# Short-convolution and gate projections moved to split high/low float32r products, with SBUF placement of the normalised activations and slot tables rearranged

A Trainium2 kernel in raw Bass, reviewed for correctness before it was run.

## The reference

~~~python
import jax, jax.numpy as jnp
from jax import lax
import numpy as np
D_MODEL = 1024
BATCH = 1
SEQ = 1024
DEPTH = 1
N_META = 16
CHUNK = 128
HGRN_HEADS = 4
HGRN_HEAD_DIM = 128
HGRN_WIDTH = HGRN_HEADS * HGRN_HEAD_DIM
CONV_GROUPS = 4
CONV_WIDTH_CH = 512
CONV_K = 3
MIX_WIDTH = HGRN_WIDTH + CONV_WIDTH_CH
IN_PROJ_WIDTH = 4 * HGRN_WIDTH + 3 * CONV_WIDTH_CH
N_EXPERTS = 64
TOP_K = 8
EXPERT_FF = 256
SHARED_FF = 256
ROUTED_SCALE = 2.5
EXPERT_BLOCK = 128
EPS = 1e-6
kernel_name = 'hymba_hgrn2_shortconv_moe'
def rmsnorm(x, g):
    xf = x.astype(jnp.float32)
    y = xf * lax.rsqrt(jnp.mean(xf * xf, axis=-1, keepdims=True) + EPS)
    return (y * g.astype(jnp.float32)).astype(x.dtype)
def group_rmsnorm(x, g, n_groups):
    shp = x.shape
    xf = x.astype(jnp.float32).reshape(shp[:-1] + (n_groups, shp[-1] // n_groups))
    y = xf * lax.rsqrt(jnp.mean(xf * xf, axis=-1, keepdims=True) + EPS)
    return (y.reshape(shp) * g.astype(jnp.float32)).astype(x.dtype)
def hgrn2_mixer(q, f_pre, i_val, g_out, lb, norm_g):
    bsz, t_len, _ = q.shape
    lb = lb.astype(jnp.float32)
    z = f_pre.astype(jnp.float32)
    log_f = jnp.log(lb + (1.0 - lb) * jax.nn.sigmoid(z))
    k = (1.0 - lb) * jax.nn.sigmoid(-z)
    pad = CHUNK - N_META
    def to_chunks(a):
        a = jnp.pad(a.astype(jnp.float32), ((0, 0), (pad, 0), (0, 0)))
        n = a.shape[1] // CHUNK
        return a.reshape(bsz, n, CHUNK, HGRN_HEADS, HGRN_HEAD_DIM).transpose(1, 0, 3, 2, 4)
    qc, kc, vc, lfc = to_chunks(q), to_chunks(k), to_chunks(i_val), to_chunks(log_f)
    causal = jnp.tril(jnp.ones((CHUNK, CHUNK), dtype=bool))
    def step(state, inp):
        qb, kb, vb, lfb = inp
        b = jnp.cumsum(lfb, axis=2)
        diff = b[:, :, :, None, :] - b[:, :, None, :, :]
        decay = jnp.exp(jnp.where(causal[:, :, None], diff, -jnp.inf))
        scores = jnp.einsum('bhtd,bhsd,bhtsd->bhts', qb, kb, decay)
        o = (jnp.einsum('bhts,bhsv->bhtv', scores, vb)
             + jnp.einsum('bhtd,bhdv->bhtv', qb * jnp.exp(b), state))
        b_last = b[:, :, -1:, :]
        state = (jnp.exp(b_last[:, :, 0, :])[..., None] * state
                 + jnp.einsum('bhsd,bhsv->bhdv', kb * jnp.exp(b_last - b), vb))
        return state, o
    s0 = jnp.zeros((bsz, HGRN_HEADS, HGRN_HEAD_DIM, HGRN_HEAD_DIM), jnp.float32)
    _, o = lax.scan(step, s0, (qc, kc, vc, lfc))
    n = o.shape[0]
    o = o.transpose(1, 0, 3, 2, 4).reshape(bsz, n * CHUNK, HGRN_WIDTH)[:, pad:]
    o = group_rmsnorm(o, norm_g, HGRN_HEADS) * jax.nn.silu(g_out.astype(jnp.float32))
    return o.astype(q.dtype)
def short_conv_mixer(b_gate, c_gate, v, conv_w, norm_g):
    u = c_gate * v
    y = lax.conv_general_dilated(
        u, conv_w[:, None, :].astype(u.dtype), window_strides=(1,),
        padding=[(CONV_K - 1, 0)], dimension_numbers=('NWC', 'WIO', 'NWC'),
        feature_group_count=CONV_WIDTH_CH)
    return group_rmsnorm(b_gate * y, norm_g, CONV_GROUPS)
def swiglu(x, w_gate, w_up, w_down):
    return (jax.nn.silu(x @ w_gate) * (x @ w_up)) @ w_down
def moe_ffn(xn, w_router, router_bias, w_gate_e, w_up_e, w_down_e, w_gate_s, w_up_s, w_down_s):
    bsz, t_len, d = xn.shape
    xt = xn.reshape(-1, d)
    n_tok = xt.shape[0]
    scores = jax.nn.sigmoid((xt @ w_router).astype(jnp.float32))
    _, top_idx = lax.top_k(scores + router_bias.astype(jnp.float32), TOP_K)
    top_s = jnp.take_along_axis(scores, top_idx, axis=-1)
    gates = top_s / jnp.sum(top_s, axis=-1, keepdims=True) * ROUTED_SCALE
    m = n_tok * TOP_K
    flat_e = top_idx.reshape(-1)
    flat_tok = jnp.repeat(jnp.arange(n_tok, dtype=jnp.int32), TOP_K)
    flat_g = gates.reshape(-1)
    order = jnp.argsort(flat_e, stable=True)
    e_sorted, tok_sorted, g_sorted = flat_e[order], flat_tok[order], flat_g[order]
    counts = jnp.bincount(flat_e, length=N_EXPERTS)
    starts = jnp.cumsum(counts) - counts
    padded = (counts + EXPERT_BLOCK - 1) // EXPERT_BLOCK * EXPERT_BLOCK
    pad_ends = jnp.cumsum(padded)
    pad_starts = pad_ends - padded
    dest = pad_starts[e_sorted] + jnp.arange(m, dtype=jnp.int32) - starts[e_sorted]
    n_blocks = -(-m // EXPERT_BLOCK) + N_EXPERTS
    rows = n_blocks * EXPERT_BLOCK
    src_tok = jnp.zeros((rows,), jnp.int32).at[dest].set(tok_sorted)
    row_gate = jnp.zeros((rows,), jnp.float32).at[dest].set(g_sorted)
    block_expert = jnp.minimum(
        jnp.searchsorted(pad_ends, jnp.arange(n_blocks) * EXPERT_BLOCK, side='right'),
        N_EXPERTS - 1)
    def expert_block(args):
        tok_idx, g, e = args
        xb = xt[tok_idx]
        yb = swiglu(xb, w_gate_e[e], w_up_e[e], w_down_e[e])
        return yb * g[:, None].astype(yb.dtype)
    y_rows = lax.map(expert_block, (src_tok.reshape(n_blocks, EXPERT_BLOCK),
                                    row_gate.reshape(n_blocks, EXPERT_BLOCK),
                                    block_expert))
    routed = jnp.zeros_like(xt).at[src_tok].add(y_rows.reshape(rows, d))
    shared = swiglu(xt, w_gate_s, w_up_s, w_down_s)
    return (routed + shared).reshape(bsz, t_len, d)
def setup_inputs(seed: int = 0) -> dict:
    key = jax.random.key(seed)
    ks = jax.random.split(key, 20)
    nrm = jax.random.normal
    return {
        'x': nrm(ks[0], (BATCH, SEQ, D_MODEL), jnp.float32),
        'meta_tokens': nrm(ks[1], (N_META, D_MODEL), jnp.float32),
        'norm_mix_g': 1.0 + 0.02 * nrm(ks[2], (DEPTH, D_MODEL), jnp.float32),
        'w_in': nrm(ks[3], (DEPTH, D_MODEL, IN_PROJ_WIDTH), jnp.float32) * D_MODEL ** -0.5,
        'lb_table': 0.5 * nrm(ks[4], (DEPTH + 1, HGRN_WIDTH), jnp.float32),
        'hgrn_norm_g': 1.0 + 0.02 * nrm(ks[5], (DEPTH, HGRN_WIDTH), jnp.float32),
        'conv_w': nrm(ks[6], (DEPTH, CONV_K, CONV_WIDTH_CH), jnp.float32) * CONV_K ** -0.5,
        'conv_norm_g': 1.0 + 0.02 * nrm(ks[7], (DEPTH, CONV_WIDTH_CH), jnp.float32),
        'w_out': nrm(ks[8], (DEPTH, MIX_WIDTH, D_MODEL), jnp.float32) * MIX_WIDTH ** -0.5,
        'norm_ffn_g': 1.0 + 0.02 * nrm(ks[9], (DEPTH, D_MODEL), jnp.float32),
        'w_router': nrm(ks[10], (DEPTH, D_MODEL, N_EXPERTS), jnp.float32) * D_MODEL ** -0.5,
        'router_bias': 0.01 * nrm(ks[11], (DEPTH, N_EXPERTS), jnp.float32),
        'w_gate_e': nrm(ks[12], (DEPTH, N_EXPERTS, D_MODEL, EXPERT_FF), jnp.float32) * D_MODEL ** -0.5,
        'w_up_e': nrm(ks[13], (DEPTH, N_EXPERTS, D_MODEL, EXPERT_FF), jnp.float32) * D_MODEL ** -0.5,
        'w_down_e': nrm(ks[14], (DEPTH, N_EXPERTS, EXPERT_FF, D_MODEL), jnp.float32) * EXPERT_FF ** -0.5,
        'w_gate_s': nrm(ks[15], (DEPTH, D_MODEL, SHARED_FF), jnp.float32) * D_MODEL ** -0.5,
        'w_up_s': nrm(ks[16], (DEPTH, D_MODEL, SHARED_FF), jnp.float32) * D_MODEL ** -0.5,
        'w_down_s': nrm(ks[17], (DEPTH, SHARED_FF, D_MODEL), jnp.float32) * SHARED_FF ** -0.5,
        'norm_final_g': 1.0 + 0.02 * nrm(ks[18], (D_MODEL,), jnp.float32),
    }
def reference(x, meta_tokens, norm_mix_g, w_in, lb_table, hgrn_norm_g, conv_w, conv_norm_g,
              w_out, norm_ffn_g, w_router, router_bias, w_gate_e, w_up_e, w_down_e,
              w_gate_s, w_up_s, w_down_s, norm_final_g):
    bsz = x.shape[0]
    meta = jnp.broadcast_to(meta_tokens.astype(x.dtype)[None], (bsz, N_META, D_MODEL))
    h = jnp.concatenate([meta, x], axis=1)
    lower_bounds = jnp.cumsum(jax.nn.softmax(lb_table.astype(jnp.float32), axis=0), axis=0)
    split_at = np.cumsum([HGRN_WIDTH] * 4 + [CONV_WIDTH_CH] * 3)[:-1].tolist()
    for l in range(DEPTH):
        xn = rmsnorm(h, norm_mix_g[l])
        proj = xn @ w_in[l]
        q, f_pre, i_val, g_out, b_gate, c_gate, v = jnp.split(proj, split_at, axis=-1)
        y_hgrn = hgrn2_mixer(q, f_pre, i_val, g_out, lower_bounds[l], hgrn_norm_g[l])
        y_conv = short_conv_mixer(b_gate, c_gate, v, conv_w[l], conv_norm_g[l])
        h = h + jnp.concatenate([y_hgrn, y_conv], axis=-1) @ w_out[l]
        h = h + moe_ffn(rmsnorm(h, norm_ffn_g[l]), w_router[l], router_bias[l],
                        w_gate_e[l], w_up_e[l], w_down_e[l],
                        w_gate_s[l], w_up_s[l], w_down_s[l])
    return rmsnorm(h, norm_final_g)[:, N_META:]
_drawn_inputs = setup_inputs
def setup_inputs(seed=0):
    import zlib
    import numpy as np
    out = dict(_drawn_inputs(seed))
    spreads = {}
    factors = {}
    for name, (base, spread) in spreads.items():
        noise = np.random.default_rng([zlib.crc32(name.encode()), seed]).standard_normal(out[name].shape)
        drawn = base * np.exp(spread * noise) if base else spread * noise
        out[name] = __import__('jax').numpy.asarray(drawn.astype(out[name].dtype))
    for name, factor in factors.items():
        out[name] = (out[name] * factor).astype(out[name].dtype)
    return out
~~~

## The kernel before

This version passed the check below.

Parts that the change does not touch are left out, as marked.

~~~python
import concourse.bass as bass
from concourse import mybir
from contextlib import ExitStack
F32 = mybir.dt.float32
F32R = mybir.dt.float32r
I32 = mybir.dt.int32
ALU = mybir.AluOpType
ACT = mybir.ActivationFunctionType
P = 128
D = 1024
KT = D // P
T = 1024
TT = T // P
META = 16
ALL = META + T
HEADS = 4
HW = HEADS * P
E_N = 64
TOPK = 8
FF = 256
EPS = 1e-6
LEVELS = [64, 32, 16, 8, 4, 2, 1]
CAP = 168
CAP1 = CAP - P
ITEMS = E_N + (T * TOPK) // CAP + 3
MORE = -(-T // CAP) - 1
ROUTED_SCALE = 2.5
COL_Q, COL_F, COL_I, COL_GB, COL_CV = 0, HW, 2 * HW, 3 * HW, 5 * HW
Z_LOW = -80.0
# ... lines 30 to 44 left out
def shared(nc, tensors):
    with ExitStack() as ctx:
        return [ctx.enter_context(nc.sbuf_tensor(name, shape, F32R)) for name, shape in tensors]
def setup(nc, ctx, ins, K):
    def sb(name, shape, dt=F32):
        return ctx.enter_context(nc.sbuf_tensor(name, shape, dt))
    K.ident = sb("ident", [P, P])
    K.ones = sb("ones", [P, P])
    K.idx = [sb("idx0", [P, ITEMS], I32), sb("idx1", [CAP1, ITEMS], I32)]
    K.gate = [sb("gate0", [P, ITEMS]), sb("gate1", [CAP1, ITEMS])]
    K.expert = sb("expert", [1, ITEMS], I32)
    K.pairs = sb("pairs", [1, 1], I32)
    K.eps = sb("eps", [P, 1])
    cv = 2 * HEADS * ALL
    K.XHP, K.WQ = shared(nc, (("xT_high", [P, cv]), ("wq_parts", [P, 2, D])))
    K.XH = K.XHP[:, 0:KT * T].rearrange("p (t n) -> p t n", t=KT)
    K.place = sb("place", [P, 2 * 3 * KT * FF])
    K.WR = [[K.place[:, (3 * i + k) * KT * FF:(3 * i + k + 1) * KT * FF] for k in range(3)] for i in range(2)]
def phase_norm(nc, ins, K):
    x = ins["x"].rearrange("b (j p) n -> p (b j) n", p=P)
    with ExitStack() as ctx:
        def sb(name, shape, dt=F32):
            return ctx.enter_context(nc.sbuf_tensor(name, shape, dt))
        xt = sb("xt", [P, TT + 1, D])
        junk = [sb(f"junk{i}", [P, D]) for i in range(2)]
        ss = sb("ss", [P, TT + 1])
        rstd = sb("rstd", [P, TT + 1])
        xs = [sb(f"xs{i}", [P, D]) for i in range(2)]
        gmix = sb("gmix", [P, KT])
        pt = [ctx.enter_context(nc.psum_tensor(f"pt{i}", [P, 4, P], F32)) for i in range(4)]
        sem = lambda n: ctx.enter_context(nc.semaphore(n))
        s_x = [sem(f"x_in{j}") for j in range(4)]
        s_m = sem("meta_in")
        s_g = sem("gmix_in")
        s_c = sem("consts_set")
# ... lines 80 to 85 left out
        s_tr = sem("x_transposed")
        s_ev, s_hi, s_lo = sem("xT_stored"), sem("xT_high"), sem("xT_low")
        block = ctx.enter_context(nc.Block())
        order = [TT] + list(range(TT))
        @block.sync
        def _(sp):
            sp.dma_start(xt[0:META, TT, :], ins["meta_tokens"]).then_inc(s_m, 16)
            for j in range(TT):
# ... lines 94 to 96 left out
                if j == 0:
                    sp.dma_start(gmix[:, :], ins["norm_mix_g"].rearrange("l (p t) -> p (l t)", t=KT)).then_inc(s_g, 16)
            sp.dma_start(K.wi[:, :, :], ins["w_in"].rearrange("l (p t) n -> p (l t) n", t=KT)[:, :, COL_I:COL_I + HW]).then_inc(s_wi, 16)
            sp.wait_ge(s_wi, 16)
        @block.gpsimd
# ... lines 102 to 109 left out
        def _(act):
            act.wait_ge(s_c, 3)
            def root(c):
                j = order[c]
                n = META if j == TT else P
                if j == TT:
                    act.wait_ge(s_m, 16)
                else:
                    act.wait_ge(s_x[j % 4], 16 * (j // 4 + 1))
                if c >= 2:
                    act.wait_ge(s_ss, c - 1)
                act.activation(junk[c % 2][0:n, :], xt[0:n, j, :], ACT.Square,
                               accum_out=ss[0:n, j:j + 1]).then_inc(s_ss, 1)
                act.wait_ge(s_ss, c + 1)
                act.activation(rstd[0:n, j:j + 1], ss[0:n, j:j + 1], ACT.Sqrt, bias=K.eps[0:n, 0:1], scale=1.0 / D).then_inc(s_rt, 1)
            def high(c):
                act.wait_ge(s_ev, c + 1)
                cols = slice((c - 1) * P, c * P)
                act.activation(K.XH[:, :, cols], K.xT[:, :, META + cols.start:META + cols.stop], ACT.Copy).then_inc(s_hi, 1)
            root(0)
            for c, j in enumerate(order):
                if c < TT:
                    root(c + 1)
                n = META if j == TT else P
                act.wait_ge(s_rs, c + 1)
                if c >= 2:
                    act.wait_ge(s_tr, c - 1)
                act.activation(xs[c % 2][0:n, :], xt[0:n, j, :], ACT.Copy, scale=rstd[0:n, j:j + 1]).then_inc(s_xs, 1)
                if c >= 2:
                    high(c - 1)
            high(TT)
        @block.vector
        def _(dve):
            def recip(c):
                j = order[c]
                n = META if j == TT else P
                dve.wait_ge(s_rt, c + 1)
                dve.reciprocal(rstd[0:n, j:j + 1], rstd[0:n, j:j + 1]).then_inc(s_rs, 1)
            def low(c):
                dve.wait_ge(s_hi, c)
                cols = slice((c - 1) * P, c * P)
                dve.tensor_tensor(K.XL[:, :, cols], K.xT[:, :, META + cols.start:META + cols.stop],
                                  K.XH[:, :, cols].bitcast(F32), ALU.subtract).then_inc(s_lo, 1)
            recip(0)
            dve.wait_ge(s_g, 16)
            for c, j in enumerate(order):
                if c < TT:
                    recip(c + 1)
                n = META if j == TT else P
                col = 0 if j == TT else META + j * P
                dve.wait_ge(s_tr, c + 1)
                for half in range(2):
                    last = dve.tensor_tensor(K.xT[:, 4 * half:4 * half + 4, col:col + n],
                                             pt[2 * (c % 2) + half][:, :, 0:n],
                                             bcast(gmix[:, 4 * half:4 * half + 4], n), ALU.mult)
                last.then_inc(s_ev, 1)
                if c >= 2:
                    low(c - 1)
            low(TT)
        @block.tensor
        def _(pe):
            pe.wait_ge(s_c, 3)
            for c, j in enumerate(order):
                n = META if j == TT else P
                pe.wait_ge(s_xs, c + 1)
                if c >= 2:
# ... lines 176 to 180 left out
def phase_mix(nc, ctx_out, ins, K):
    w_in = ins["w_in"].rearrange("l (p t) n -> p (l t) n", t=KT)
    def keep(name, shape, dt=F32):
        return ctx_out.enter_context(nc.sbuf_tensor(name, shape, dt))
    (WI1,) = shared(nc, (("wi_low", [P, KT, HW]),))
    K.QO = keep("QO", [P, HEADS, T])
    K.CV = K.place[:, 0:2 * HEADS * ALL].rearrange("p (c t) -> p c t", t=ALL)
    K.ng = keep("ng", [P, 2, HEADS])
    with ExitStack() as ctx:
        def sb(name, shape, dt=F32):
            return ctx.enter_context(nc.sbuf_tensor(name, shape, dt))
        def ps(name, shape):
            return ctx.enter_context(nc.psum_tensor(name, shape, F32))
        sem = lambda n: ctx.enter_context(nc.semaphore(n))
        (WI0,) = shared(nc, (("wi_high", [P, KT, HW]),))
        FP = sb("FP", [P, HEADS, ALL])
        VT = sb("VT", [P, TT, HW])
        VM = sb("VM", [META, HW])
        wi = K.wi
        spare = wi[:, :, :].rearrange("p t n -> p (t n)")
        WI = (WI0, WI1)
        WS = [[m[:, k, :].rearrange("p (t n) -> p t n", t=KT) for k in two] for two, m in (((2, 3), K.WF), ((0, 1), K.WQ))]
        wbuf = [sb(f"wbuf{i}", [P, KT, P])[:, :, :] for i in range(2)] + \
            [spare[:, D * i:D * i + D].rearrange("p (t n) -> p t n", t=KT) for i in range(2)]
        masks = sb("masks", [P, len(LEVELS), HEADS * 64], mybir.dt.int16)
        restart = sb("restart", [P, HEADS, P])
        cw = sb("cw", [P, 3, HEADS])
        names = ("Z", "EZ", "SG", "KK", "BB", "QS", "QE", "DK", "KE", "KTS", "VC", "ST", "SCT")
        placed = (6 * KT * FF - 2 * HEADS * ALL) // HW
        def tile(k, name):
            if k >= placed:
                return sb(name, [P, HEADS, P])
            start = 2 * HEADS * ALL + k * HW
            return K.place[:, start:start + HW].rearrange("p (h t) -> p h t", h=HEADS)
        rest = K.place[:, 2 * HEADS * ALL + placed * HW:]
        term = rest[:, 0:256]
        lbw = rest[:, 256:256 + 5 * HEADS].rearrange("p (k h) -> p k h", h=HEADS)
        lbt = rest[:, 288:288 + 2 * HEADS].rearrange("p (k h) -> p k h", h=HEADS)
        Z, EZ, SG, KK, BB, QS, QE, DK, KE, KTS, VC, ST, SCT = (tile(k, n) for k, n in enumerate(names))
        FV, LF = Z, EZ
        DD, WW = ([spare[:, 2 * D + HW * (2 * k + i):2 * D + HW * (2 * k + i + 1)].rearrange("p (h t) -> p h t", h=HEADS)
                   for i in range(2)] for k in range(2))
        blast = sb("blast", [P, HEADS])
        oml, lb = lbw[:, 3, :], lbw[:, 2, :]
        bank = [ps(f"bank{i}", [P, 512]) for i in range(2)]
        bankm = ps("bankm", [P, 512])
        sc = [ps(f"sc{i}", [P, HEADS * P]) for i in range(2)]
# ... lines 228 to 246 left out
        V_GROUPS = TT + 1
        NI = KT // 2
        @block.sync
        def _(sp):
# ... lines 251 to 257 left out
            with sp.Fori(0, L1) as i:
                for s, col in ((0, COL_F), (1, COL_Q)):
                    sp.wait_ge(s_wfree[s], i + 1)
                    sp.sem_inc(s_t, 1)
                    sp.dma_start(wbuf[s][:, :, :], w_in[:, :, bass.ds(i * P + col, P)]).then_inc(s_w[s], 16)
            with sp.Fori(0, L2) as i:
                for s, col in ((2, COL_CV), (3, COL_GB)):
                    sp.wait_ge(s_wfree[s], i + 1)
                    sp.sem_inc(s_t, 1)
                    sp.dma_start(wbuf[s][:, :, :], w_in[:, :, bass.ds(i * P + col, P)]).then_inc(s_w[s], 16)
        @block.gpsimd
        def _(pool):
# ... lines 270 to 283 left out
            for h in range(HEADS):
                stored = V_GROUPS + 5 * L1 + 5 * (HEADS + h)
                C, V, B = K.CV[:, h, :], K.CV[:, HEADS + h, :], K.GB[:, HEADS + h, :]
                y = V[:, META:ALL]
                half = T // 2
                for k in range(2):
                    pool.wait_ge(s_out, stored + 2 + k)
                    u = slice(META - 2 if k == 0 else META + half, META + half * (k + 1))
                    step(pool.tensor_tensor(C[:, u], C[:, u], V[:, u], ALU.mult))
# ... lines 293 to 299 left out
                for k in range(2):
                    tokens = slice(k * half, k * half + half)
                    pool.wait_ge(s_out, stored + 4 + k)
                    step(pool.tensor_tensor(y[:, tokens], y[:, tokens], B[:, tokens], ALU.mult))
        @block.tensor
        def _(pe):
            def group(out, n, lhs, rhs):
                for t in range(KT):
                    last = pe.matmul(out, lhs(t), rhs(t), start=(t == 0), stop=(t == KT - 1))
                last.then_inc(s_mm, 1)
            def products(out, lhs, rhs, t):
                pe.matmul(out, lhs[0], rhs[0], start=(t == 0), stop=False)
                pe.matmul(out, lhs[0], rhs[1], start=False, stop=False)
                return pe.matmul(out, lhs[1], rhs[0], start=False, stop=(t == KT - 1))
            for j in range(V_GROUPS):
                if j >= 2:
                    pe.wait_ge(s_out, j - 1)
                if j == TT:
                    group(bank[j % 2][0:META, :], META, lambda t: K.xT[:, t, 0:META], lambda t: wi[:, t, :])
                    break
                for t in range(KT):
                    if j == 0 and t % 2 == 0:
                        pe.wait_ge(s_wsl, t // 2 + 1)
                    last = products(bank[j % 2][:, :], [x[:, t, j * P:j * P + P] for x in (K.XH, K.XL)],
                                    [w[:, t, :] for w in WI], t)
                last.then_inc(s_mm, 1)
            def project(s, b, base):
                cols = slice(512 * b, 512 * b + 512)
                pe.wait_ge(s_out, base - 1)
                for t in range(KT):
                    last = products(bank[b][:, :], [w[:, t, :] for w in WS[s]], [x[:, t, cols] for x in (K.XH, K.XL)], t)
                last.then_inc(s_mm, 1)
            def project_meta(s, base):
                pe.wait_ge(s_out, base - 1)
                group(bankm[:, 0:META], META, lambda t: wbuf[s][:, t, :], lambda t: K.xT[:, t, 0:META])
            pe.wait_ge(s_mm, V_GROUPS)
            for s in range(4):
                pe.sem_inc(s_wfree[s], 1)
            with pe.Fori(0, L1) as i:
                base = i * 5 + V_GROUPS
                pe.wait_ge(s_w[0], i * 16 + 16)
                project_meta(0, base)
                pe.wait_ge(s_wsl, i * 2 + (NI + 1))
                project(0, 0, base + 1)
                project(0, 1, base + 2)
                pe.sem_inc(s_t, 1)
                pe.wait_ge(s_mm, base + 3)
                pe.sem_inc(s_wfree[0], 1)
                pe.wait_ge(s_wsl, i * 2 + (NI + 2))
                project(1, 0, base + 3)
                project(1, 1, base + 4)
                pe.wait_ge(s_mm, base + 5)
                pe.sem_inc(s_wfree[1], 1)
            pe.wait_ge(s_ke, 1)
# ... lines 354 to 360 left out
            with pe.Fori(0, L2) as i:
                base = i * 5 + V_GROUPS + 5 * L1
                NS = len(LEVELS) + 1
                def level(l):
# ... lines 365 to 369 left out
                    else:
# ... lines 371 to 373 left out
                        W = WW[l % 2]
                        for h in range(HEADS):
                            late = W[:, h, :].rearrange("p (b z r) -> p b z r", z=2, r=half)[:, :, 1, :]
                            last = pe.matmul(sc[l % 2][:, h * 64:(h + 1) * 64], W[:, h, :], late, start=True, stop=True)
                    last.then_inc(s_s, 1)
                def pieces():
                    for s, blk, k in ((2, 0, 1), (2, 1, 2), (3, 0, 3), (3, 1, 4)):
                        pe.wait_ge(s_out, base + k - 1)
                        if (s, blk) == (3, 0):
                            pe.wait_ge(s_w[3], i * 16 + 16)
                        cols = slice(META + 512 * blk, META + 512 * blk + 512)
                        for t in range(KT):
                            last = pe.matmul(bank[blk][:, :], wbuf[s][:, t, :], K.xT[:, t, cols], start=(t == 0), stop=(t == KT - 1))
                            if t == KT - 1:
                                last.then_inc(s_mm, 1)
                            yield
                rest = pieces()
                def project_some(n):
                    for _ in range(n):
                        next(rest)
                pe.wait_ge(s_w[2], i * 16 + 16)
                project_meta(2, base)
                project_some(3)
                level(0)
                project_some(5)
                level(1)
                project_some(3)
                level(2)
# ... lines 402 to 404 left out
                level(4)
                pe.wait_ge(s_mm, base + 3)
                pe.sem_inc(s_wfree[2], 1)
                project_some(3)
# ... lines 409 to 421 left out
                last.then_inc(s_st, 1)
                pe.wait_ge(s_mm, base + 5)
                pe.sem_inc(s_wfree[3], 1)
                pe.wait_ge(s_p, i * NS + NS + 1)
# ... lines 426 to 431 left out
        def _(act):
            for k in range(NI):
                pair = slice(2 * k, 2 * k + 2)
                act.activation(WI[0][:, pair, :], wi[:, pair, :], ACT.Copy).then_inc(s_wsh, 1)
            for j in range(V_GROUPS):
                act.wait_ge(s_mm, j + 1)
                if j < TT:
                    act.copy(VT[:, j, :], bank[j % 2][:, :]).then_inc(s_out, 1)
                else:
                    act.copy(VM[:, :], bank[j % 2][0:META, :]).then_inc(s_out, 1)
            act.wait_ge(s_lbx, 1)
            act.activation(lbw[:, 0:2, :], lbw[:, 0:2, :], ACT.Exp).then_inc(s_lbe, 1)
            def store(base, k, out, src):
                act.wait_ge(s_mm, base + k)
                act.sem_inc(s_t, 1)
                act.copy(out, src).then_inc(s_out, 1)
            with act.Fori(0, L1) as i:
                base = i * 5 + V_GROUPS
                for s in range(2):
                    act.wait_ge(s_w[s], i * 16 + 16)
                    act.sem_inc(s_t, 1)
                    act.activation(WS[s][0], wbuf[s], ACT.Copy).then_inc(s_wsh, 1)
                store(base, 1, FP[:, bass.ds(i, 1), 0:META], bankm[:, 0:META])
                store(base, 2, FP[:, bass.ds(i, 1), META:META + 512], bank[0][:, :])
                store(base, 3, FP[:, bass.ds(i, 1), META + 512:ALL], bank[1][:, :])
                store(base, 4, K.QO[:, bass.ds(i, 1), 0:512], bank[0][:, :])
                store(base, 5, K.QO[:, bass.ds(i, 1), 512:T], bank[1][:, :])
            def exp_z(n, turn):
                act.wait_ge(s_zz, turn)
                act.activation(EZ[:, :, 0:n], Z[:, :, 0:n], ACT.Exp, scale=-1.0).then_inc(s_ez, 1)
            def log_f(n, turn):
                act.wait_ge(s_fv, turn)
                act.activation(LF[:, :, 0:n], FV[:, :, 0:n], ACT.Ln).then_inc(s_lf, 1)
            exp_z(META, 1)
            log_f(META, 1)
            act.wait_ge(s_de, 1)
            act.activation(DK[:, :, 0:META], DK[:, :, 0:META], ACT.Exp).then_inc(s_ee, 1)
            act.wait_ge(s_kt, 1)
            act.copy(KTS[0:META, :, :], kt_ps[0:META, :, :]).then_inc(s_kts, 1)
            exp_z(P, 2)
            log_f(P, 2)
            def turn(i, ahead):
                base = i * 5 + V_GROUPS + 5 * L1
                def decays(l):
                    act.wait_ge(s_dd, i * len(LEVELS) + l + 1)
                    if l >= 2:
                        act.wait_ge(s_s, i * (len(LEVELS) + 1) + l)
                    act.activation(WW[(l + 1) % 2][:, :, :], DD[l % 2][:, :, :], ACT.Exp).then_inc(s_ww0, 1)
                act.wait_ge(s_oev, i + 1)
                act.sem_inc(s_t, 1)
                act.copy(QS[:, :, :], K.QO[:, :, bass.ds(i * P, P)]).then_inc(s_cp, 1)
                act.copy(VC[:, :, :].rearrange("p h v -> p (h v)"), VT[:, bass.ds(i, 1), :]).then_inc(s_cp, 1)
                store(base, 1, K.CV[:, bass.ds(i, 1), 0:META], bankm[:, 0:META])
                decays(0)
                act.wait_ge(s_de, i + 2)
                act.activation(DK[:, :, :], DK[:, :, :], ACT.Exp)
                act.activation(QE[:, :, :], BB[:, :, :], ACT.Exp).then_inc(s_ee, 1)
                decays(1)
                store(base, 2, K.CV[:, bass.ds(i, 1), META:META + 512], bank[0][:, :])
                decays(2)
                decays(3)
                if ahead:
                    exp_z(P, i + 3)
                decays(4)
                store(base, 3, K.CV[:, bass.ds(i, 1), META + 512:ALL], bank[1][:, :])
                decays(5)
                decays(6)
                store(base, 4, K.GB[:, bass.ds(i, 1), 0:512], bank[0][:, :])
                act.wait_ge(s_kt, i + 2)
                act.copy(KTS[:, :, :], kt_ps[:, :, :]).then_inc(s_kts, 1)
                if ahead:
                    log_f(P, i + 3)
                store(base, 5, K.GB[:, bass.ds(i, 1), 512:T], bank[1][:, :])
                act.wait_ge(s_o, i + 1)
                act.sem_inc(s_t, 1)
                act.copy(K.QO[:, :, bass.ds(i * P, P)], o_ps[:, :, :]).then_inc(s_oev, 1)
            with act.Fori(0, L2 - 1) as i:
                turn(i, True)
            turn(L2 - 1, False)
        @block.vector
        def _(dve):
            step = Chain(dve, s_d)
            tt, ts, stt = nc.vector.tensor_tensor, nc.vector.tensor_scalar, nc.vector.scalar_tensor_tensor
            for k in range(NI):
                pair = slice(2 * k, 2 * k + 2)
                dve.wait_ge(s_wsh, k + 1)
                tt(WI[1][:, pair, :], wi[:, pair, :], WI[0][:, pair, :].bitcast(F32), ALU.subtract).then_inc(s_wsl, 1)
            dve.wait_ge(s_lb, 16)
            step(tt(lbw[:, 4, :], lbt[:, 0, :], lbt[:, 1, :], ALU.max))
            tt(lbw[:, 0, :], lbt[:, 0, :], lbw[:, 4, :], ALU.subtract)
            tt(lbw[:, 1, :], lbt[:, 1, :], lbw[:, 4, :], ALU.subtract).then_inc(s_lbx, 1)
            dve.wait_ge(s_lbe, 1)
            step(tt(lbw[:, 4, :], lbw[:, 0, :], lbw[:, 1, :], ALU.add))
# ... lines 525 to 530 left out
            def sigmoid(n, turn):
                dve.wait_ge(s_ez, turn)
                step(ts(SG[:, :, 0:n], EZ[:, :, 0:n], 1.0, None, ALU.add))
                step(nc.vector.reciprocal(SG[:, :, 0:n], SG[:, :, 0:n]))
            def gate(n):
                step(tt(FV[:, :, 0:n], SG[:, :, 0:n], bcast(oml, n), ALU.mult))
                step(tt(SG[:, :, 0:n], EZ[:, :, 0:n], SG[:, :, 0:n], ALU.mult))
# ... lines 538 to 551 left out
            with dve.Fori(0, L1) as i:
                for s in range(2):
                    dve.wait_ge(s_wsh, i * 2 + (NI + s + 1))
                    dve.sem_inc(s_t, 1)
                    tt(WS[s][1], wbuf[s], WS[s][0].bitcast(F32), ALU.subtract).then_inc(s_wsl, 1)
            dve.wait_ge(s_out, V_GROUPS + 5 * L1)
            dve.wait_ge(s_cst, 1 + len(LEVELS))
            clamp(META, FP[:, :, 0:META])
            sigmoid(META, 1)
            gate(META)
            sums(META, 1)
            end_log(META)
# ... lines 564 to 567 left out
            sigmoid(P, 2)
            gate(P)
            dve.wait_ge(s_st, 1)
            step(nc.vector.tensor_copy(ST[:, :, :], st_ps[:, :, :]))
            dve.sem_inc(s_stk, 1)
            dve.sem_inc(s_oev, 1)
            dve.sem_inc(s_p, 1)
            def halves(x, half):
                v = x.rearrange("p h (b z r) -> p (h b) z r", z=2, r=half)
                return v[:, :, 0, :], v[:, :, 1, :]
            def turn(i, ahead):
                NL = len(LEVELS)
                dve.wait_ge(s_oev, i + 1)
                dve.sem_inc(s_t, 1)
                sums(P, i + 2)
                dve.wait_ge(s_cp, i * 2 + 2)
                dve.sem_inc(s_kq, 1)
                def logs(l):
# ... lines 586 to 588 left out
                    ref = b0[:, :, half - 1:half].to_broadcast([P, n, half])
                    tt(d0, ref, b0, ALU.subtract)
                    tt(d1, b1, ref, ALU.subtract).then_inc(s_dd, 1)
                def factors(l):
                    half = LEVELS[l]
# ... lines 594 to 619 left out
                dve.sem_inc(s_ke, 1)
                for l in range(1, NL):
                    factors(l)
                    if l + 2 < NL:
                        logs(l + 2)
                    keep_scores(l - 1)
                    if ahead and l == 1:
                        clamp(P, FP[:, :, bass.ds(i * P + (META + P), P)])
                    if ahead and l == 3:
                        sigmoid(P, i + 3)
                    if ahead and l == 4:
                        gate(P)
                keep_scores(NL - 1)
                dve.wait_ge(s_st, i + 2)
# ... lines 634 to 643 left out
def phase_out(nc, ins, K, h2_d, xn2_d):
    w_out = ins["w_out"].rearrange("l (c p) n -> p (l c) n", p=P)
    x = ins["x"].rearrange("b (j p) n -> p (b j) n", p=P)
    G, YC = K.GB[:, 0:HEADS, :], K.CV[:, HEADS:2 * HEADS, META:ALL]
    with ExitStack() as ctx:
        def sb(name, shape, dt=F32):
            return ctx.enter_context(nc.sbuf_tensor(name, shape, dt))
        def ps(name, shape):
            return ctx.enter_context(nc.psum_tensor(name, shape, F32))
        sem = lambda n: ctx.enter_context(nc.semaphore(n))
# ... lines 654 to 656 left out
        H = [spare[:, i * D:i * D + D] for i in range(2)]
# ... lines 658 to 660 left out
        Y = [sb(f"Y{i}", [P, 2 * HEADS, P]) for i in range(2)]
        SQ = sb("SQ", [P, 2 * HEADS, P])
        RT = [sb(f"RT{i}", [P, 2 * HEADS, P]) for i in range(2)]
# ... lines 664 to 684 left out
        def _(sp):
# ... lines 686 to 689 left out
            sp.dma_start(gffn[:, :], ins["norm_ffn_g"].to_broadcast([P, D])).then_inc(s_c, 16)
            sp.dma_start(K.wr, ins["w_router"].rearrange("l (p t) n -> p (l t) n", t=KT)).then_inc(s_w, 16)
            sp.dma_start(K.bias, ins["router_bias"].to_broadcast([P, E_N])).then_inc(s_w, 16)
            sp.wait_ge(s_z, 1)
            for base in range(T, T + CAP, P):
# ... lines 695 to 704 left out
            sp.wait_ge(s_st, 16 * (4 + 2 * TT))
            sp.wait_ge(s_w, 32)
        @block.gpsimd
        def _(pool):
# ... lines 709 to 787 left out
        def _(dve):
            step = Chain(dve, s_d)
            tt, stt = nc.vector.tensor_tensor, nc.vector.scalar_tensor_tensor
            for h in range(HEADS):
                dve.wait_ge(s_sig, h + 1)
                stt(G[:, h, :], G[:, h, :], K.ng[:, 0, h:h + 1], sg[h % 2][:, :], ALU.mult, ALU.mult).then_inc(s_gate, 1)
            def mix(j):
                dve.wait_ge(s_rt, j + 1)
                if j >= 2:
# ... lines 797 to 800 left out
                for h in range(HEADS):
                    stt(y[:, HEADS + h, :], YC[:, h, cols], K.ng[:, 1, h:h + 1], R[:, HEADS + h, :], ALU.mult, ALU.mult)
                tt(y[:, 0:HEADS, :], y[:, 0:HEADS, :], G[:, :, cols], ALU.mult).then_inc(s_y, 1)
            dve.wait_ge(s_gate, HEADS)
            mix(0)
# ... lines 806 to 822 left out
def phase_route(nc, ins, K, h2_d, acc_d, tbl_d):
    with ExitStack() as ctx:
        def sb(name, shape, dt=F32):
            return ctx.enter_context(nc.sbuf_tensor(name, shape, dt))
        def ps(name, shape):
            return ctx.enter_context(nc.psum_tensor(name, shape, F32))
        sem = lambda n: ctx.enter_context(nc.semaphore(n))
# ... lines 830 to 833 left out
        MS = sb("MS", [P, TT, E_N])
# ... lines 835 to 853 left out
        LT = sb("LT", [E_N, T])
        sgs = sb("sgs", [P, 512])
        H = [sb(f"HH{i}", [P, D]) for i in range(2)]
# ... lines 857 to 924 left out
        def _(pe):
# ... lines 926 to 954 left out
            pe.wait_ge(s_ex, 1)
            pe.matmul(tp[0:1, 0:ITEMS - E_N], tex[:, 0:1], K.ident[:, 0:ITEMS - E_N], start=True, stop=True).then_inc(s_er, 1)
            hidden(1, 0)
            hidden(1, 1)
# ... lines 959 to 988 left out
        def _(dve):
            step = Chain(dve, s_d)
            tt, ts, stt = nc.vector.tensor_tensor, nc.vector.tensor_scalar, nc.vector.scalar_tensor_tensor
            def shared(g):
                b, f = divmod(g, 2)
                dve.wait_ge(s_sg, g + 1)
# ... lines 995 to 1076 left out
def phase_experts(nc, ins, K, xn2_d, acc_d):
    weights = expert_weights(ins)
    WR = K.WR
    with ExitStack() as ctx:
        def sb(name, shape, dt=F32):
            return ctx.enter_context(nc.sbuf_tensor(name, shape, dt))
        def ps(name, shape):
            return ctx.enter_context(nc.psum_tensor(name, shape, F32))
        sem = lambda n: ctx.enter_context(nc.semaphore(n))
        two = range(2)
        WH = [[sb(f"WH{i}{k}", [P, KT * FF], F32R) for k in range(3)] for i in two]
        WL = [[sb(f"WL{i}{k}", [P, KT * FF], F32R) for k in range(3)] for i in two]
        XG = [(sb(f"XG{i}", [P, D]), sb(f"XH{i}", [CAP1, D])) for i in two]
        XS = [sb(f"XS{i}", [P, KT, 2, CAP], F32R) for i in two]
        GS, US, SS, HF = (sb(n, [P, 2, CAP]) for n in ("GS", "US", "SS", "HF"))
        HH = [sb(f"hidh{i}", [P, 2, 2 * P], F32R) for i in two]
        HL = [sb(f"hidr{i}", [P, 2, 2 * P], F32R) for i in two]
        YE = (sb("YE", [P, D]), sb("YF", [CAP1, D]))
# ... lines 1095 to 1112 left out
        LIMIT = ITEMS // 2 - 1
        WIDE = KT * FF
        PIECES = [(0, 0, WIDE), (1, 0, WIDE // 2), (1, WIDE // 2, WIDE)]
        NP = len(PIECES)
# ... lines 1117 to 1119 left out
        def _(sp):
            def load(n, q, matrices):
                e = sp.value_load(K.expert[0:1, bass.ds(n, 1)], min_val=0, max_val=E_N - 1)
                for k in matrices:
# ... lines 1124 to 1127 left out
                    elif k < 2:
                        sp.wait_ge(s_lo, n * NP - 2 * NP + (1, 3)[k])
                        sp.sem_inc(turn["sp"], 1)
                    sp.dma_start(WR[q][k][:, :].rearrange("p (o t f) -> p o t f", o=1, t=src.shape[2]), src[:, bass.ds(e, 1), :, :]) \
# ... lines 1132 to 1143 left out
        def _(pool):
            def gather(q, n, first):
                for r in two:
                    pool.tensor_copy(gi[q][r][:, :], K.idx[r][:, bass.ds(n, 1)]).then_inc(s_pi, 1)
                pool.wait_ge(s_pi, first + 2)
                pool.sem_inc(turn["pool"], 1)
# ... lines 1150 to 1152 left out
            def add_rows(i, q, copies, ahead):
# ... lines 1154 to 1156 left out
                for r in two:
                    pool.tensor_copy(si[q][r][:, :], K.idx[r][:, bass.ds(n, 1)]).then_inc(s_pi, 1)
                pool.wait_ge(s_pi, copies + 2)
                pool.sem_inc(turn["pool"], 1)
# ... lines 1161 to 1197 left out
        def _(pe):
# ... lines 1199 to 1206 left out
            def gate_up(q, n, g):
                f, k = divmod(g, 2)
                if f == 0:
                    pe.wait_ge(s_lo, n * NP + (1, 3)[k])
                if g in (0, 3):
                    pe.wait_ge(s_gk, n * 4 + 1 + g // 3)
# ... lines 1213 to 1270 left out
        def _(act):
            act.sem_inc(s_ya, 1)
            def high(k, q, n, loads):
                m, a, b = PIECES[k]
                if loads is not None:
                    act.wait_ge(s_gu, n * 4 - 4)
                    act.wait_ge(s_raw[q][m], loads * 16)
                act.activation(WH[q][m][:, a:b], WR[q][m][:, a:b], ACT.Copy).then_inc(s_hi, 1)
            def high_down(q, n, loads):
                if not isinstance(n, int):
                    act.wait_ge(s_y, n * 4 - 3)
                    act.wait_ge(s_raw[q][2], loads * 16)
                act.activation(WH[q][2][:, :], WR[q][2][:, :], ACT.Copy).then_inc(s_dhi, 1)
            def keep(c, q, n):
                act.wait_ge(s_tp, n * 3 + c + 1)
                tiles = slice(3 * c, min(3 * c + 3, KT))
                act.activation(XS[q][:, tiles, 0, :], xp[c % 2][:, 0:tiles.stop - tiles.start, :], ACT.Copy).then_inc(s_xh, 1)
            def sigmoid(f, n):
                act.wait_ge(s_gk, n * 4 + 2 * f + 2)
# ... lines 1290 to 1337 left out
        def _(dve):
# ... lines 1339 to 1342 left out
            def low(k, q, n):
                m, a, b = PIECES[k]
                dve.wait_ge(s_hi, n * NP + k + 1)
                tt(WL[q][m][:, a:b], WR[q][m][:, a:b], WH[q][m][:, a:b].bitcast(F32), ALU.subtract).then_inc(s_lo, 1)
            def low_down(q, n):
                dve.wait_ge(s_dhi, n + 1)
                tt(WL[q][2][:, :], WR[q][2][:, :], WH[q][2][:, :].bitcast(F32), ALU.subtract).then_inc(s_dlo, 1)
            def keep(c, q, n):
                dve.wait_ge(s_xh, n * 3 + c + 1)
# ... lines 1352 to 1358 left out
            def hidden(f, q, n):
# ... lines 1360 to 1365 left out
                step(nc.vector.tensor_copy(HH[q][:, f, 0:CAP], HF[:, f, :]))
                tt(HL[q][:, f, 0:CAP], HF[:, f, :], HH[q][:, f, 0:CAP].bitcast(F32), ALU.subtract).then_inc(s_he, 1)
            def turn_(i, q, ahead):
                n, o = i * 2 + q, 1 - q
# ... lines 1370 to 1416 left out
def phase_final(nc, ins, K, acc_d, out):
    with ExitStack() as ctx:
        def sb(name, shape, dt=F32):
            return ctx.enter_context(nc.sbuf_tensor(name, shape, dt))
        sem = lambda n: ctx.enter_context(nc.semaphore(n))
        A = [sb(f"A{j}", [P, D]) for j in range(TT)]
# ... lines 1423 to 1431 left out
        def _(sp):
# ... lines 1433 to 1438 left out
            for j in range(TT):
                sp.wait_ge(s_o, j + 1)
                sp.dma_start(outv[:, j, :], A[j][:, :]).then_inc(s_out, 16)
            sp.wait_ge(s_out, 16 * TT)
        @block.scalar
        def _(act):
# ... lines 1445 to 1459 left out
def build(nc, ins, out):
    h2_d = nc.dram_tensor("h2_rows", (T + CAP, D), F32, kind="Internal").ap()
    xn2_d = nc.dram_tensor("xn2_rows", (T + CAP, D), F32, kind="Internal").ap()
    acc_d = nc.dram_tensor("acc_rows", (T + CAP, D), F32, kind="Internal").ap()
    tbl_d = nc.dram_tensor("slot_table", (ITEMS * CAP, 2), F32, kind="Internal").ap()
    class Kept:
        pass
    K = Kept()
    with ExitStack() as ctx:
        setup(nc, ctx, ins, K)
        with ExitStack() as wide:
            K.xT = wide.enter_context(nc.sbuf_tensor("xT", [P, KT, ALL], F32))
            with ExitStack() as mix:
                (K.WF,) = shared(nc, (("wf_parts", [P, 4, D]),))
                K.wi = mix.enter_context(nc.sbuf_tensor("wi", [P, KT, HW], F32))
                (K.XL,) = shared(nc, (("xT_low", [P, KT, T]),))
                K.GB = mix.enter_context(nc.sbuf_tensor("GB", [P, 2 * HEADS, T], F32))
                phase_norm(nc, ins, K)
                phase_mix(nc, mix, ins, K)
                phase_out(nc, ins, K, h2_d, xn2_d)
            phase_route(nc, ins, K, h2_d, acc_d, tbl_d)
        phase_experts(nc, ins, K, xn2_d, acc_d)
        phase_final(nc, ins, K, acc_d, out)
_INS = ["x", "meta_tokens", "norm_mix_g", "w_in", "lb_table", "hgrn_norm_g", "conv_w", "conv_norm_g", "w_out", "norm_ffn_g",
        "w_router", "router_bias", "w_gate_e", "w_up_e", "w_down_e", "w_gate_s", "w_up_s", "w_down_s", "norm_final_g"]
def kernel(**inputs):
# ... lines 1486 to 1490 left out
    for name in _INS:
        a = np.ascontiguousarray(inputs[name])
        arrays[f"in_{name}"] = a
        ins[name] = nc.dram_tensor(f"in_{name}", a.shape, mybir.dt.from_np(a.dtype), kind="ExternalInput").ap()
    out = nc.dram_tensor("out_0", (1, T, D), F32, kind="ExternalOutput").ap()
# ... lines 1496 to 1499 left out
~~~

## The change

The second projection loop (COL_CV and COL_GB columns) used plain fp32 matmuls on `K.xT`. It now uses the same three-product float32r split (`products`) as the value, forget and query projections. ACT and DVE split each arriving weight block into `WC[s]`, and the activations come from `K.XH`/`K.XL`, with `K.xm`/`K.XM` for the 16 meta tokens. The fp32 transposed activations are therefore no longer kept. `K.XH` moves onto the later `K.xT` bytes, `K.WQ` sits under `K.CV`, and `VM` borrows the slot tables so that everything still fits.

~~~diff
--- before.py
+++ after.py
@@ -49,16 +49,15 @@
     def sb(name, shape, dt=F32):
         return ctx.enter_context(nc.sbuf_tensor(name, shape, dt))
     K.ident = sb("ident", [P, P])
     K.ones = sb("ones", [P, P])
-    K.idx = [sb("idx0", [P, ITEMS], I32), sb("idx1", [CAP1, ITEMS], I32)]
-    K.gate = [sb("gate0", [P, ITEMS]), sb("gate1", [CAP1, ITEMS])]
+    K.tab = sb("tables", [P, 4 * ITEMS + 60])
+    K.idx = [K.tab[0:n, k * ITEMS:(k + 1) * ITEMS].bitcast(I32) for k, n in enumerate((P, CAP1))]
+    K.gate = [K.tab[0:n, (2 + k) * ITEMS:(3 + k) * ITEMS] for k, n in enumerate((P, CAP1))]
     K.expert = sb("expert", [1, ITEMS], I32)
     K.pairs = sb("pairs", [1, 1], I32)
     K.eps = sb("eps", [P, 1])
-    cv = 2 * HEADS * ALL
-    K.XHP, K.WQ = shared(nc, (("xT_high", [P, cv]), ("wq_parts", [P, 2, D])))
-    K.XH = K.XHP[:, 0:KT * T].rearrange("p (t n) -> p t n", t=KT)
+    (K.WQ,) = shared(nc, (("wq_parts", [P, 2, D]),))
     K.place = sb("place", [P, 2 * 3 * KT * FF])
     K.WR = [[K.place[:, (3 * i + k) * KT * FF:(3 * i + k + 1) * KT * FF] for k in range(3)] for i in range(2)]
 def phase_norm(nc, ins, K):
     x = ins["x"].rearrange("b (j p) n -> p (b j) n", p=P)
@@ -69,8 +68,9 @@
         junk = [sb(f"junk{i}", [P, D]) for i in range(2)]
         ss = sb("ss", [P, TT + 1])
         rstd = sb("rstd", [P, TT + 1])
         xs = [sb(f"xs{i}", [P, D]) for i in range(2)]
+        xn = [sb(f"xn{i}", [P, KT, P]) for i in range(2)]
         gmix = sb("gmix", [P, KT])
         pt = [ctx.enter_context(nc.psum_tensor(f"pt{i}", [P, 4, P], F32)) for i in range(4)]
         sem = lambda n: ctx.enter_context(nc.semaphore(n))
         s_x = [sem(f"x_in{j}") for j in range(4)]
@@ -124,9 +124,9 @@
                 act.activation(rstd[0:n, j:j + 1], ss[0:n, j:j + 1], ACT.Sqrt, bias=K.eps[0:n, 0:1], scale=1.0 / D).then_inc(s_rt, 1)
             def high(c):
                 act.wait_ge(s_ev, c + 1)
                 cols = slice((c - 1) * P, c * P)
-                act.activation(K.XH[:, :, cols], K.xT[:, :, META + cols.start:META + cols.stop], ACT.Copy).then_inc(s_hi, 1)
+                act.activation(K.XH[:, :, cols], xn[c % 2][:, :, :], ACT.Copy).then_inc(s_hi, 1)
             root(0)
             for c, j in enumerate(order):
                 if c < TT:
                     root(c + 1)
@@ -137,8 +137,9 @@
                 act.activation(xs[c % 2][0:n, :], xt[0:n, j, :], ACT.Copy, scale=rstd[0:n, j:j + 1]).then_inc(s_xs, 1)
                 if c >= 2:
                     high(c - 1)
             high(TT)
+            act.activation(K.XM[0][:, :, :], K.xm[:, :, :], ACT.Copy).then_inc(s_hi, 1)
         @block.vector
         def _(dve):
             def recip(c):
                 j = order[c]
@@ -147,26 +148,30 @@
                 dve.reciprocal(rstd[0:n, j:j + 1], rstd[0:n, j:j + 1]).then_inc(s_rs, 1)
             def low(c):
                 dve.wait_ge(s_hi, c)
                 cols = slice((c - 1) * P, c * P)
-                dve.tensor_tensor(K.XL[:, :, cols], K.xT[:, :, META + cols.start:META + cols.stop],
+                dve.tensor_tensor(K.XL[:, :, cols], xn[c % 2][:, :, :],
                                   K.XH[:, :, cols].bitcast(F32), ALU.subtract).then_inc(s_lo, 1)
             recip(0)
             dve.wait_ge(s_g, 16)
             for c, j in enumerate(order):
                 if c < TT:
                     recip(c + 1)
                 n = META if j == TT else P
-                col = 0 if j == TT else META + j * P
+                kept = K.xm if j == TT else xn[c % 2]
+                if c >= 3:
+                    dve.wait_ge(s_lo, c - 2)
                 dve.wait_ge(s_tr, c + 1)
                 for half in range(2):
-                    last = dve.tensor_tensor(K.xT[:, 4 * half:4 * half + 4, col:col + n],
+                    last = dve.tensor_tensor(kept[:, 4 * half:4 * half + 4, :],
                                              pt[2 * (c % 2) + half][:, :, 0:n],
                                              bcast(gmix[:, 4 * half:4 * half + 4], n), ALU.mult)
                 last.then_inc(s_ev, 1)
                 if c >= 2:
                     low(c - 1)
             low(TT)
+            dve.wait_ge(s_hi, TT + 1)
+            dve.tensor_tensor(K.XM[1][:, :, :], K.xm[:, :, :], K.XM[0][:, :, :].bitcast(F32), ALU.subtract).then_inc(s_lo, 1)
         @block.tensor
         def _(pe):
             pe.wait_ge(s_c, 3)
             for c, j in enumerate(order):
@@ -194,15 +199,17 @@
         sem = lambda n: ctx.enter_context(nc.semaphore(n))
         (WI0,) = shared(nc, (("wi_high", [P, KT, HW]),))
         FP = sb("FP", [P, HEADS, ALL])
         VT = sb("VT", [P, TT, HW])
-        VM = sb("VM", [META, HW])
+        VM = K.tab[0:META, 0:HW]
         wi = K.wi
         spare = wi[:, :, :].rearrange("p t n -> p (t n)")
         WI = (WI0, WI1)
         WS = [[m[:, k, :].rearrange("p (t n) -> p t n", t=KT) for k in two] for two, m in (((2, 3), K.WF), ((0, 1), K.WQ))]
+        WCH = shared(nc, (("wc_high0", [P, KT, P]), ("wc_high1", [P, KT, P])))
         wbuf = [sb(f"wbuf{i}", [P, KT, P])[:, :, :] for i in range(2)] + \
             [spare[:, D * i:D * i + D].rearrange("p (t n) -> p t n", t=KT) for i in range(2)]
+        WC = [(WCH[i], K.WF[:, i, :].rearrange("p (t n) -> p t n", t=KT)) for i in range(2)]
         masks = sb("masks", [P, len(LEVELS), HEADS * 64], mybir.dt.int16)
         restart = sb("restart", [P, HEADS, P])
         cw = sb("cw", [P, 3, HEADS])
         names = ("Z", "EZ", "SG", "KK", "BB", "QS", "QE", "DK", "KE", "KTS", "VC", "ST", "SCT")
@@ -314,9 +321,9 @@
             for j in range(V_GROUPS):
                 if j >= 2:
                     pe.wait_ge(s_out, j - 1)
                 if j == TT:
-                    group(bank[j % 2][0:META, :], META, lambda t: K.xT[:, t, 0:META], lambda t: wi[:, t, :])
+                    group(bank[j % 2][0:META, :], META, lambda t: K.xm[:, t, :], lambda t: wi[:, t, :])
                     break
                 for t in range(KT):
                     if j == 0 and t % 2 == 0:
                         pe.wait_ge(s_wsl, t // 2 + 1)
@@ -330,9 +337,9 @@
                     last = products(bank[b][:, :], [w[:, t, :] for w in WS[s]], [x[:, t, cols] for x in (K.XH, K.XL)], t)
                 last.then_inc(s_mm, 1)
             def project_meta(s, base):
                 pe.wait_ge(s_out, base - 1)
-                group(bankm[:, 0:META], META, lambda t: wbuf[s][:, t, :], lambda t: K.xT[:, t, 0:META])
+                group(bankm[:, 0:META], META, lambda t: wbuf[s][:, t, :], lambda t: K.xm[:, t, :])
             pe.wait_ge(s_mm, V_GROUPS)
             for s in range(4):
                 pe.sem_inc(s_wfree[s], 1)
             with pe.Fori(0, L1) as i:
@@ -376,24 +383,27 @@
                             late = W[:, h, :].rearrange("p (b z r) -> p b z r", z=2, r=half)[:, :, 1, :]
                             last = pe.matmul(sc[l % 2][:, h * 64:(h + 1) * 64], W[:, h, :], late, start=True, stop=True)
                     last.then_inc(s_s, 1)
                 def pieces():
-                    for s, blk, k in ((2, 0, 1), (2, 1, 2), (3, 0, 3), (3, 1, 4)):
+                    for s, blk, k in ((0, 0, 1), (0, 1, 2), (1, 0, 3), (1, 1, 4)):
                         pe.wait_ge(s_out, base + k - 1)
-                        if (s, blk) == (3, 0):
-                            pe.wait_ge(s_w[3], i * 16 + 16)
-                        cols = slice(META + 512 * blk, META + 512 * blk + 512)
+                        if (s, blk) == (1, 0):
+                            pe.wait_ge(s_wsl, i * 2 + (NI + 2 * L1 + 2))
+                        cols = slice(512 * blk, 512 * blk + 512)
                         for t in range(KT):
-                            last = pe.matmul(bank[blk][:, :], wbuf[s][:, t, :], K.xT[:, t, cols], start=(t == 0), stop=(t == KT - 1))
+                            last = products(bank[blk][:, :], [w[:, t, :] for w in WC[s]], [x[:, t, cols] for x in (K.XH, K.XL)], t)
                             if t == KT - 1:
                                 last.then_inc(s_mm, 1)
                             yield
                 rest = pieces()
                 def project_some(n):
                     for _ in range(n):
                         next(rest)
-                pe.wait_ge(s_w[2], i * 16 + 16)
-                project_meta(2, base)
+                pe.wait_ge(s_wsl, i * 2 + (NI + 2 * L1 + 1))
+                pe.wait_ge(s_out, base - 1)
+                for t in range(KT):
+                    last = products(bankm[:, 0:META], [w[:, t, :] for w in WC[0]], [x[:, t, :] for x in K.XM], t)
+                last.then_inc(s_mm, 1)
                 project_some(3)
                 level(0)
                 project_some(5)
                 level(1)
@@ -455,8 +465,12 @@
                 store(base, 2, FP[:, bass.ds(i, 1), META:META + 512], bank[0][:, :])
                 store(base, 3, FP[:, bass.ds(i, 1), META + 512:ALL], bank[1][:, :])
                 store(base, 4, K.QO[:, bass.ds(i, 1), 0:512], bank[0][:, :])
                 store(base, 5, K.QO[:, bass.ds(i, 1), 512:T], bank[1][:, :])
+            def split_high(s, i):
+                act.wait_ge(s_w[2 + s], i * 16 + 16)
+                act.sem_inc(s_t, 1)
+                act.activation(WC[s][0][:, :, :], wbuf[2 + s], ACT.Copy).then_inc(s_wsh, 1)
             def exp_z(n, turn):
                 act.wait_ge(s_zz, turn)
                 act.activation(EZ[:, :, 0:n], Z[:, :, 0:n], ACT.Exp, scale=-1.0).then_inc(s_ez, 1)
             def log_f(n, turn):
@@ -467,8 +481,9 @@
             act.wait_ge(s_de, 1)
             act.activation(DK[:, :, 0:META], DK[:, :, 0:META], ACT.Exp).then_inc(s_ee, 1)
             act.wait_ge(s_kt, 1)
             act.copy(KTS[0:META, :, :], kt_ps[0:META, :, :]).then_inc(s_kts, 1)
+            split_high(0, 0)
             exp_z(P, 2)
             log_f(P, 2)
             def turn(i, ahead):
                 base = i * 5 + V_GROUPS + 5 * L1
@@ -486,8 +501,9 @@
                 act.wait_ge(s_de, i + 2)
                 act.activation(DK[:, :, :], DK[:, :, :], ACT.Exp)
                 act.activation(QE[:, :, :], BB[:, :, :], ACT.Exp).then_inc(s_ee, 1)
                 decays(1)
+                split_high(1, i)
                 store(base, 2, K.CV[:, bass.ds(i, 1), META:META + 512], bank[0][:, :])
                 decays(2)
                 decays(3)
                 if ahead:
@@ -500,8 +516,9 @@
                 act.wait_ge(s_kt, i + 2)
                 act.copy(KTS[:, :, :], kt_ps[:, :, :]).then_inc(s_kts, 1)
                 if ahead:
                     log_f(P, i + 3)
+                    split_high(0, i + 1)
                 store(base, 5, K.GB[:, bass.ds(i, 1), 512:T], bank[1][:, :])
                 act.wait_ge(s_o, i + 1)
                 act.sem_inc(s_t, 1)
                 act.copy(K.QO[:, :, bass.ds(i * P, P)], o_ps[:, :, :]).then_inc(s_oev, 1)
@@ -571,8 +588,13 @@
             step(nc.vector.tensor_copy(ST[:, :, :], st_ps[:, :, :]))
             dve.sem_inc(s_stk, 1)
             dve.sem_inc(s_oev, 1)
             dve.sem_inc(s_p, 1)
+            def split_low(s, i):
+                dve.wait_ge(s_wsh, i * 2 + (NI + 2 * L1 + s + 1))
+                dve.sem_inc(s_t, 1)
+                tt(WC[s][1], wbuf[2 + s], WC[s][0][:, :, :].bitcast(F32), ALU.subtract).then_inc(s_wsl, 1)
+            split_low(0, 0)
             def halves(x, half):
                 v = x.rearrange("p h (b z r) -> p (h b) z r", z=2, r=half)
                 return v[:, :, 0, :], v[:, :, 1, :]
             def turn(i, ahead):
@@ -622,8 +644,12 @@
                     factors(l)
                     if l + 2 < NL:
                         logs(l + 2)
                     keep_scores(l - 1)
+                    if l == 1:
+                        split_low(1, i)
+                    if ahead and l == 6:
+                        split_low(0, i + 1)
                     if ahead and l == 1:
                         clamp(P, FP[:, :, bass.ds(i * P + (META + P), P)])
                     if ahead and l == 3:
                         sigmoid(P, i + 3)
@@ -1467,10 +1493,13 @@
     K = Kept()
     with ExitStack() as ctx:
         setup(nc, ctx, ins, K)
         with ExitStack() as wide:
-            K.xT = wide.enter_context(nc.sbuf_tensor("xT", [P, KT, ALL], F32))
+            (K.XH,) = shared(nc, (("xT_high", [P, KT, T]),))
+            K.xT = wide.enter_context(nc.sbuf_tensor("xT", [P, KT, T], F32))
             with ExitStack() as mix:
+                K.xm = mix.enter_context(nc.sbuf_tensor("xT_meta", [P, KT, META], F32))
+                K.XM = [mix.enter_context(nc.sbuf_tensor(f"xT_meta{i}", [P, KT, META], F32R)) for i in range(2)]
                 (K.WF,) = shared(nc, (("wf_parts", [P, 4, D]),))
                 K.wi = mix.enter_context(nc.sbuf_tensor("wi", [P, KT, HW], F32))
                 (K.XL,) = shared(nc, (("xT_low", [P, KT, T]),))
                 K.GB = mix.enter_context(nc.sbuf_tensor("GB", [P, 2 * HEADS, T], F32))
~~~

## The check

The check is the build for the chip, then a run in the instruction-level simulator with its race detector on. The run must end, and the outputs must be finite and agree with the reference within bounds. The ways it can end:

A. it passes
B. a data race: two accesses to the same memory (SBUF, PSUM or DRAM) that nothing orders, a PSUM bank conflict among them
C. a semaphore race: a wait that different increments can meet, or an increment or clear that is not ordered with a wait and can change what the wait sees
D. deadlock or hang: instructions wait on each other for ever, whether the build finds the cycle, the simulator stops, or the run times out
E. NaN or inf turns up in an output or on the way
F. wrong values: finite, but they differ from the reference by more than the check allows
G. a read of memory that was never written or still holds another tile's data, or an access out of bounds
H. the build refuses the kernel: no space, an operand or instruction that the hardware rules do not allow, or a check of the builder such as low-precision accumulation
I. the chip stops the program with an error

## The review, before the run

`shared` enters its tensors in a local ExitStack and leaves it on return. Each such tensor therefore lies on whatever is allocated next. This is safe only while no data is overwritten through one name before its last read through the other, so the pairs that the change touches are checked below.

**`K.XL` and `K.GB` (least trusted).** The unchanged lines `(K.XL,) = shared(nc, (("xT_low", [P, KT, T]),))` and `K.GB = ... [P, 2 * HEADS, T]` put both on the same 8192 floats per partition. `GB[:, i, :]` is exactly `XL[:, i, :]`.
- Before the change, `XL` was last read in the L1 loop, and `GB` was first written in L2.
- Now `pieces()` reads `x[:, t, cols] for x in (K.XH, K.XL)` for every t in every L2 trip. ACT still runs `store(base, 4, K.GB[:, bass.ds(i, 1), 0:512], ...)` and `store(base, 5, ...)` in each trip.
- Trip 0 reads good data and then replaces `XL[:, 0, :]` with the first g_out block. Trip 1 multiplies the high weights by that block, and by trip 7 seven of the eight k-tiles are g_out/b_gate values.
- With weights near 1/32 and gate values near 1, one bad tile adds about sqrt(128)/32 ≈ 0.35 to projections of size about 1. Seven add about 0.9. This damages c_gate, v, g_out and b_gate, then the routing.

**Does a race report come first?** Store 4 waits `s_mm >= base+4`, after both reads of columns 0:512 in that trip. Store 5 waits `base+5`, after both reads of 512:1024. The next trip's first piece waits `s_out >= base`, which is all five stores of the trip before. Every conflicting pair is ordered, so the overwrite is silent. The data are finite projections, so no NaN arises.

**Other overlaps, found safe.**
- `XH` lies on `xT`. The visible mix code no longer touches `xT`.
- `WQ` (2048 floats) lies under `CV` rows 0–1. It is used only in L1, and the first CV store waits for an L2 `s_mm` count.
- `WCH[0/1]` lie on `wbuf0/1`. Their last PE, ACT and DVE uses are in L1. ACT has passed the L1 `s_mm` waits before `split_high`.
- `WC[s][1]` is `WF[:, s]`, the same bytes as `wbuf[2+s]`. The subtraction is elementwise in place, after ACT's read through `s_wsh`. `DD`/`WW` begin at float 2048, beyond both.
- `VM` needs 512 of the 520 floats of `tab`. The slot tables belong to the later routing phase.

**Counts.** `s_wsh` and `s_wsl` reach 4+8=12 before L2. Trip i then uses 13+2i and 14+2i, matching `NI + 2 * L1 + s + 1` on DVE and both PE waits. `split_high(0, i + 1)` needs `s_w[2] >= 16(i+2)`. That load needs `s_wfree[2] >= i+2`, given after `s_mm >= base+3`, so PE has finished with `WC[0]`.

**Deadlock.** `split_low(0, i+1)` at l == 6 waits for ACT. ACT needs `s_kt`, `s_fv` and the load, all from work ahead of that point as far as the visible order shows. `split_low(1, i)` waits for ACT's `split_high(1, i)` and needs nothing from PE past level 1, before PE reaches its third piece group. No cycle was found.

**phase_norm.** `xn[c%2]` is rewritten at c >= 3 after `s_lo >= c-2`, and `low` had waited for `s_hi`. The final XM split uses `s_hi` value TT+1 = 9, matching eight tiles plus one. Shapes [P,4,16] and [P,4,128] agree.

**Space.** The visible phase_mix allocations come to about 52,980 floats against 53,248. The Trainium skill's SBUF page gives about 208 KiB usable per partition on trn2. Removing `VM` pays for `xm`/`XM`. Experts gain only about 160 bytes.

**PSUM.** The products for `bankm` and `bank[0/1]` start once and accumulate in separate banks, under the same `s_out` guards as before.

**Remaining doubt.** Omitted uses of `K.xT` with its old width, or a build rule on float32r operands, could fail earlier.

Chances: A 5%, B 4%, C 1%, D 3%, E 1%, F 80%, G 2%, H 3%, I 1%.

Forecast: F

## The result

The version read memory that it had not written, or went out of bounds.

~~~text
RuntimeError: Attempt to read data for sbuf tensor xT_low (id: 21) accessed memory that's potentially conflicting with
  - GB (line 1505, 
~~~

## Why

**The fault.** The unchanged lines in `build` lay two tensors on the same bytes:

`(K.XL,) = shared(nc, (("xT_low", [P, KT, T]),))`
`K.GB = mix.enter_context(nc.sbuf_tensor("GB", [P, 2 * HEADS, T], F32))`

`shared` leaves its ExitStack on return, so `GB` is allocated where `xT_low` was. Each has 8 × 1024 = 8192 floats per partition, so `GB[:, i, :]` has the same bytes as `XL[:, i, :]`.

This was safe before the change. `XL` was last read by `project` in the L1 loop, and in the visible code `GB` is first written by stores 4 and 5 of the L2 loop. The earlier version passed with the same overlap, so the simulator does not object to the allocation alone. It objects to a read through the old name after the new name has taken the bytes.

The change makes `pieces()` in L2 read `[x[:, t, cols] for x in (K.XH, K.XL)]` for all eight `t`, in every trip.

**Order of events**, with `base` the value for trip 0:
- The meta group and the first three piece groups bring `s_mm` to base+4.
- ACT passes the wait of `store(base, 4, K.GB[:, bass.ds(i, 1), 0:512], bank[0][:, :])` and writes the bytes of `XL[:, 0, 0:512]`.
- The fourth group reads only columns 512:1024, so byte for byte it misses that write.
- At base+5, store 5 writes the bytes of `XL[:, 0, 512:1024]`.
- In trip 1 the first piece waits for `s_out` at base+5, which is all five stores. At t = 0, the second matmul in `products` reads `XL[:, 0, 0:512]`.

Those bytes now hold `GB`, and this matches the message: a read for `xT_low` conflicting with `GB`. The accesses are ordered by semaphores, so no race report comes first.

**The neighbouring move.** `XH` used to lie under `K.place`, whose first part is `K.CV`. L2 writes `CV` and now reads `XH`, and the diff moves `XH` onto the bytes of `xT`. `XL` had the same problem with `GB` and was left in place.

**Parts not named by the message.** The part of it that is shown does not name `xn`, `K.xm`/`K.XM`, `VM` in `K.tab`, the `WC` buffers or the new semaphore counts.

**Repair.** None is shown. Reordering the stores within a trip cannot help, because every L2 trip reads all of `XL`, up to the last.

Giving `XL` its own bytes needs 8192 more floats per partition. The review's sum of about 52,980 against 53,248 leaves about 270, so that does not fit as laid out.

The smallest repair the evidence supports is to return the L2 projections to `wbuf[s]` and the fp32 `K.xT`, with the storage they had. The earlier version has this and passed; as an edit to this version it is not run. Sending the L2 results for `GB` to DRAM (through an SBUF staging tile), or to bytes that are dead throughout L2, would keep the split, if the GpSimd reads of `K.GB[:, HEADS + h, :]` and the later phase follow the data to its new place. That is also not run.

**Not settled.** The message is cut off and names no trip or engine. If the checker tracks more coarsely than bytes, the fourth group of trip 0 could already have tripped it. The run stopped here, so the later phases of this version are untested.

## On a chip

Yes, by the code: the overlap is real, so from the second L2 trip the matmuls would take stored gate projections as the low part of the activations. The values would be finite and wrong, with no error, and by the last trip seven of the eight `XL` tiles would be replaced. This rests on the allocation lines and the store order; no chip run is shown.

## The review in hindsight

The review found the cause exactly: the pair `XL`/`GB`, the two stores, and the damage from trip 1 on. It chose another letter, F at 80% with G at 2%.

The step that went wrong is the second half of "Every conflicting pair is ordered, so the overwrite is silent." It ruled out a race report and NaN, then argued as if nothing else watches memory before the outputs are compared. It did not ask whether the simulator tracks which tensor owns the bytes.

The code gave the needed fact. `xT_low` and `GB` are two separately named allocations, not two views of one tensor. The read goes through the first name after a write through the second, so it is itself a read of bytes that hold another tensor's data. That read happens long before any output exists, so it had to be weighed ahead of wrong values.

Its account of the `s_mm` and `s_out` waits holds and explains why no race was reported. Its size for the numerical damage was never tested.

## What to carry to other kernels

When a change adds a later reader to a buffer that shares bytes with another tensor, recheck the last read of the old name against the first write of the new one, for every operand of the new reader. If one operand has to be moved off its cover, check its partner in the same product too. Where two separately allocated tensors overlap, this simulator refused a read through one name of bytes since written through the other, even though semaphores ordered the accesses, so weigh that refusal before wrong values.
